# A change to a kernel

A Trainium2 kernel in Tile. Each change is traced through the code before it is run; then its result is given, and at the end why.

## The inputs

From the reference program:

~~~python
D_MODEL = 1024
BATCH = 1
SEQ = 512
DEPTH = 1
GLA_HEADS = 4
GLA_DK = 128
GLA_DV = 256
GLA_GATE_RANK = 16
GLA_GATE_NORM = 16.0
GLA_CHUNK = 64
SWA_HEADS = 16
SWA_KV_HEADS = 4
SWA_HEAD_DIM = 64
SWA_WINDOW = 128
SWA_BLOCK = 128
ROPE_THETA = 500000.0
ROPE_DIM = SWA_HEAD_DIM // 4
PEER_HEADS = 8
PEER_NKEYS = 128
PEER_EXPERTS = PEER_NKEYS * PEER_NKEYS
PEER_QDIM = 256
PEER_TOPK = 16
PEER_TOKEN_BLOCK = 128
NORM_EPS = 1e-6
GLA_KW = GLA_HEADS * GLA_DK
GLA_VW = GLA_HEADS * GLA_DV
SWA_QW = SWA_HEADS * SWA_HEAD_DIM
SWA_KVW = SWA_KV_HEADS * SWA_HEAD_DIM
IN_SPLITS = (GLA_KW, GLA_KW, GLA_VW, GLA_VW, GLA_GATE_RANK, SWA_QW, SWA_KVW, SWA_KVW, D_MODEL, D_MODEL)
IN_WIDTH = sum(IN_SPLITS)
IN_SPLIT_POINTS = tuple(int(v) for v in np.cumsum(IN_SPLITS)[:-1])
kernel_name = 'hybrid_gla_swa_sink_peer'
_drawn_inputs = setup_inputs
def setup_inputs(seed: int = 0) -> dict:
    key = jax.random.key(seed)
    ks = jax.random.split(key, 17)
    f32 = jnp.float32
    nrm = lambda k, shape, scale: jax.random.normal(k, shape, f32) * scale
    return {
        'x': nrm(ks[0], (BATCH, SEQ, D_MODEL), 1.0),
        'norm_mix_g': 1.0 + nrm(ks[1], (DEPTH, D_MODEL), 0.02),
        'w_in': nrm(ks[2], (DEPTH, D_MODEL, IN_WIDTH), D_MODEL ** -0.5),
        'w_gk2': nrm(ks[3], (DEPTH, GLA_GATE_RANK, GLA_KW), GLA_GATE_RANK ** -0.5),
        'b_gk': nrm(ks[4], (DEPTH, GLA_KW), 0.1),
        'gla_norm_g': 1.0 + nrm(ks[5], (DEPTH, GLA_DV), 0.02),
        'q_norm_g': 1.0 + nrm(ks[6], (DEPTH, SWA_HEAD_DIM), 0.02),
        'k_norm_g': 1.0 + nrm(ks[7], (DEPTH, SWA_HEAD_DIM), 0.02),
        'attn_sinks': nrm(ks[8], (DEPTH, SWA_HEADS), 0.1),
        'w_branch_a': nrm(ks[9], (DEPTH, GLA_VW, D_MODEL), GLA_VW ** -0.5),
        'w_branch_b': nrm(ks[10], (DEPTH, SWA_QW, D_MODEL), SWA_QW ** -0.5),
        'w_out': nrm(ks[11], (DEPTH, D_MODEL, D_MODEL), D_MODEL ** -0.5),
        'norm_ffn_g': 1.0 + nrm(ks[12], (DEPTH, D_MODEL), 0.02),
        'w_peer_q': nrm(ks[13], (DEPTH, D_MODEL, PEER_HEADS * PEER_QDIM), D_MODEL ** -0.5),
        'peer_sub_keys': nrm(ks[14], (DEPTH, PEER_HEADS, 2, PEER_NKEYS, PEER_QDIM // 2), (PEER_QDIM // 2) ** -0.5),
        'peer_u': nrm(ks[15], (DEPTH, PEER_EXPERTS, D_MODEL), D_MODEL ** -0.5),
        'peer_v': nrm(ks[16], (DEPTH, PEER_EXPERTS, D_MODEL), D_MODEL ** -0.5),
    }
def setup_inputs(seed=0):
    import zlib
    import numpy as np
    out = dict(_drawn_inputs(seed))
    spreads = {}
    factors = {'norm_mix_g': 3.965,
     'b_gk': 4.169,
     'gla_norm_g': 8.0,
     'q_norm_g': 8.0,
     'k_norm_g': 8.0,
     'attn_sinks': 8.0,
     'norm_ffn_g': 8.0,
     'w_peer_q': 3.943,
     'peer_sub_keys': 3.952,
     'peer_u': 4.374,
     'peer_v': 3.92}
    for name, (base, spread) in spreads.items():
        noise = np.random.default_rng([zlib.crc32(name.encode()), seed]).standard_normal(out[name].shape)
        drawn = base * np.exp(spread * noise) if base else spread * noise
        out[name] = __import__('jax').numpy.asarray(drawn.astype(out[name].dtype))
    for name, factor in factors.items():
        out[name] = (out[name] * factor).astype(out[name].dtype)
    return out
~~~

## The kernel

This version passes the check below. Parts that the changes do not touch are left out, as marked.

~~~python
from contextlib import ExitStack
import numpy as np
import concourse.bass as bass
import concourse.tile as tile
from concourse import mybir
from concourse._compat import with_exitstack
F32 = mybir.dt.float32
F32R = mybir.dt.float32r
BF = mybir.dt.bfloat16
I32 = mybir.dt.int32
U32 = mybir.dt.uint32
AF = mybir.ActivationFunctionType
OP = mybir.AluOpType
AX = mybir.AxisListType
PSUM = bass.MemoryType.PSUM
DRAM = bass.MemoryType.DRAM
D = 1024
T = 512
NT = 4
KB = 8
EPS = 1e-6
NEG = -1e30
SM = dict(gmix=(0, 8), gffn=(8, 16), glag=(16, 18), bgk=(18, 22), qg=(22, 86), kg=(86, 150),
          sink=(150, 166), cos=(166, 198), sin=(198, 230))
NSM = 230
WB = (2, 3)
NGA = 5
NXU = 3
RS = (4, 7, 8, 10, 11, 11, 12, 12, 13, 13, 14, 14, 15, 15, 16, 16, 17, 17, 18, 18, 19, 19, 20, 20, 21, 21, 22, 22)
POOLLO = 8
DS = (1, 3, 5, 7, 9, 11, 13, 16)
LO = ((0, 2, 16, 0), (2, 2, 8, 32), (4, 4, 4, 48), (8, 8, 1, 64))
GH = [[f"gk{h}", f"gq{h}", f"gv{h}", f"gv{h}"] for h in range(4)]
UNITS = (["skv"] * 4 + ["glr"] + ["sq"] * 8 + ["gr"] * 8 + ["gb"] * 8
# ... lines 35 to 51 stand in the diff
XP_ = XG * XR
TG = 128 + XG
TB = 128 - XG
TD = T - TG
CT = 32
NCK = TD // CT
# ... lines 58 to 64 stand in the diff
    nc = tc.nc
    ctx.enter_context(tc.manual_schedule())
    P = ctx.enter_context(tc.tile_pool(name="keep", bufs=1, side="left"))
    PS = ctx.enter_context(tc.tile_pool(name="psum", bufs=1, space=PSUM))
    sF = ctx.enter_context(ExitStack())
    F = sF.enter_context(tc.tile_pool(name="front", bufs=1, side="right"))
    xt = F.tile([128, KB, T], F32, name="xt", tag="gr")
    sm = P.tile([128, NSM], F32, name="sm")
    nc.sync.dma_start(sm, smalls)
    def S(n):
        return sm[:, SM[n][0]:SM[n][1]]
    ones = F.tile([128, 128], F32, name="ones")
    nc.vector.memset(ones, 1.0)
    eps = P.tile([128, 1], F32, name="eps")
    nc.vector.memset(eps, EPS)
    jp = F.tile([128, 128], I32, name="jp")
    nc.gpsimd.iota(jp, pattern=[[1, 128]], base=0, channel_multiplier=-1)
    ident = P.tile([128, 128], F32, name="ident")
    nc.vector.tensor_scalar(ident, jp, 0.0, None, op0=OP.is_equal)
    DR = ctx.enter_context(tc.tile_pool(name="scratch", bufs=1, space=DRAM))
    g3 = DR.tile([NB // 4 * 128 * 512, 1], F32, name="g3")
    zero = F.tile([128, 128], F32, name="zero")
    nc.gpsimd.memset(zero, 0.0)
    zq = [0]
    def zero_fill():
        if zq[0] < 16:
            nc.sync.dma_start(g3.rearrange("(n p a b) c -> n p a (b c)", n=16, p=128, b=128)[zq[0]],
                              zero[:, None, :].to_broadcast([128, 8, 128]))
            zq[0] += 1
    class Stream:
        def __init__(self, nraw, nsp, ahead):
            self.src, self.raw, self.hi, self.sp = [], {}, {}, {}
            self.nraw, self.nsp, self.ahead = nraw, nsp, ahead
            self.nd = self.nh = self.ns = 0
            self.lo_eng = lambda u: nc.gpsimd
            self.defer, self.goal, self.more = False, 0, 0
        def tile(self, tag, dt, u, n):
            k = u - len(UNITS)
            if k >= 0 and k % (n + 1) == n:
                return Dn.tile([128, 1024], dt, name=f"{tag}{u}", tag=tag + "x", bufs=1)
            return P.tile([128, 1024], dt, name=f"{tag}{u}", tag=tag, bufs=n)
        def dmas(self, n):
            while self.nd < min(n, len(self.src)):
                r = self.tile("raw", F32, self.nd, self.nraw)
                nc.sync.dma_start(r, self.src[self.nd])
                self.raw[self.nd] = r
                self.nd += 1
        def his(self, n):
            while self.nh < min(n, len(self.src)):
                u = self.nh
                self.dmas(u + 1)
                hi = self.tile("whi", F32R, u, self.nsp)
                nc.scalar.copy(hi, self.raw[u])
                self.hi[u] = hi
                self.nh += 1
        def splits(self, n):
            while self.ns < min(n, len(self.src)):
                u = self.ns
                self.his(u + 1)
                r, hi = self.raw.pop(u), self.hi.pop(u)
                lo = P.tile([128, 1024], F32R, name=f"wlo{u}", tag="wlo", bufs=self.nsp)
                self.lo_eng(u).tensor_tensor(lo, r, hi.bitcast(F32), OP.subtract)
                self.sp[u] = (hi, lo)
                self.ns += 1
        def get(self, u):
# ... lines 130 to 135 left out
            return self.sp.pop(u)
    st = Stream(3, 3, 2)
    for i in range(len(UNITS)):
        st.src.append(wst[i])
    if uT is not None:
        for kind, b in DENSE:
            st.src.append(uT[b] if kind == "U" else vv[b])
# ... lines 143 to 156 left out
    def split(hi_ap, lo_ap, src, lo_eng=None, hi_eng=None):
        (hi_eng or nc.scalar.copy)(hi_ap, src)
        (lo_eng or nc.gpsimd).tensor_tensor(lo_ap, src, hi_ap.bitcast(F32), OP.subtract)
    def proj(w, act, n=T, c0=0, bank=None, each=None):
        whi, wlo = w
        ahi, alo = act
        ps = bank if bank is not None else mbank()
        whi = whi.rearrange("p (k c) -> p k c", k=KB)
        wlo = wlo.rearrange("p (k c) -> p k c", k=KB)
        for kb in range(KB):
            for i, (a, b) in enumerate(((whi, ahi), (whi, alo), (wlo, ahi))):
                nc.tensor.matmul(ps[:, :n], a[:, kb, :], b[:, kb, c0:c0 + n],
# ... lines 169 to 171 left out
        return ps
# ... lines 173 to 187 left out
    def newton(r, src, sc, m):
        nc.vector.tensor_scalar(m, src, sc, EPS, OP.mult, OP.add)
# ... lines 190 to 210 left out
    def x_norm():
        for kb in range(KB):
# ... lines 213 to 216 left out
            elif kb > 1:
# ... lines 218 to 231 left out
    H = (hhi, hlo)
# ... lines 233 to 284 left out
    def transpose_to(dst, srcs, tag):
# ... lines 286 to 288 left out
        nc.scalar.copy(dst, p[:, :len(srcs) * 128].rearrange("p (a b) -> p a b", b=128))
# ... lines 290 to 335 left out
    def fillers():
        while fill:
            fill.pop(0)()
        st.splits(st.goal)
        st.dmas(st.goal + st.nraw - st.ahead)
    def swa():
        st_ = {}
        def a(i):
# ... lines 344 to 357 left out
            if t:
                nc.scalar.copy(m, spv[:, :, 128:])
# ... lines 360 to 391 left out
        def c(i):
            t, kvb, hf = i // 4, (i // 2) % 2, i % 2
            pc, pp = st_.pop(i)
# ... lines 395 to 422 left out
    def step(n=1):
        for _ in range(n):
            while side:
# ... lines 426 to 428 left out
                except StopIteration:
                    side.pop(0)
# ... lines 431 to 434 left out
    def tick():
        wait[0] -= 1
        while wait[0] <= 0 and side:
            try:
                wait[0] += next(side[0]) or 4
            except StopIteration:
                side.pop(0)
        wait[0] = max(wait[0], 0)
    side.append(x_norm())
# ... lines 444 to 448 left out
    banks = [mbank() for _ in range(NT)]
# ... lines 450 to 455 left out
    side.append(k_prep())
    w = unit("glr")
    ps = proj(w, H, each=tick)
    glr = W.tile([16, T], F32, name="glr")
    nc.scalar.copy(glr, ps[0:16, :])
# ... lines 461 to 479 left out
    side.append(decay())
    for c in range(2):
        banks = [mbank() for _ in range(NT)]
# ... lines 483 to 487 left out
        side.append(q_prep(c))
    gr = F.tile([128, KB, T], F32, name="gr", tag="gr")
    NR = 3
    late, fill = [], []
    def gr_act(d):
        fill.append(lambda: nc.scalar.activation(gb[:, d], gr[:, d], AF.Tanh, scale=0.5))
        late.append(d)
    def gr_late():
        while fill:
            fill.pop(0)()
        while late:
            d = late.pop(0)
            nc.vector.scalar_tensor_tensor(gr[:, d], gb[:, d], 1.0, gr[:, d], OP.add, OP.mult)
    for d in range(8):
        w = unit("gr")
        if d == NR:
            flush()
            gb = F.tile([128, KB, T], F32, name="gb", tag="gb")
            side.append(swa())
            nm[0] = 3
            st.defer = True
        ps = proj(w, H, each=tick)
        nc.vector.tensor_tensor(gr[:, d], ps, rb, OP.mult)
# ... lines 511 to 515 left out
    for d in range(8):
# ... lines 517 to 519 left out
        ps = proj(w, H, each=tick)
        gr_late()
        nc.vector.tensor_tensor(gb[:, d], ps, rb, OP.mult)
        (fill.append if st.defer else lambda f: f())(lambda d=d: nc.scalar.activation(gb[:, d], gb[:, d], AF.Tanh, scale=0.5))
    flush()
    nm[0] = 4
    while fill:
        fill.pop(0)()
# ... lines 528 to 532 left out
    for i in range(2):
        a_ = G.tile([128, NT, 128], F32, name=f"am{i}")
        nc.gpsimd.memset(a_, 0.0)
        am.append(a_)
    qk, vh = {}, {}
    def rr_step(n=1):
        for _ in range(n):
            if side:
                g = side.pop(0)
                try:
                    next(g)
                    side.append(g)
# ... lines 545 to 553 left out
    def gla_units(h):
        for n in ("gk", "gq"):
            w = unit(f"{n}{h}")
            ps = proj(w, H)
            t_ = G.tile([128, T], F32, name=f"{n}{h}", tag=n, bufs=2)
            nc.vector.tensor_tensor(t_, ps, rb, OP.mult)
            qk[n, h] = t_
            yield
        banks = [mbank()[:, :256] for _ in range(NT)]
# ... lines 563 to 572 left out
    def gla(h):
# ... lines 574 to 593 left out
        nc.scalar.copy(dd, c8(e3)[:, :, 63])
# ... lines 595 to 611 left out
        nc.scalar.copy(A[0:64, :, 64:128], a[0:64, 1, :, 0:64])
# ... lines 613 to 621 left out
        nc.scalar.copy(ke, kp)
# ... lines 623 to 627 left out
        for t in range(3):
            n = G.tile([128, 256], F32, name="state", tag="state", bufs=3)
            if t == 0:
                nc.scalar.copy(n, s[:, 0])
            else:
                nc.vector.scalar_tensor_tensor(n, stt[t], dt[:, t:t + 1], s[:, t], OP.mult, OP.add)
            stt.append(n)
        yield
        for eb in range(2):
# ... lines 637 to 643 left out
            nc.scalar.copy(oT[:, 2 * h + eb], o)
            yield
        sqs = []
        for eb in range(2):
            s_ = G.tile([128, T], F32, name="gsq", tag="gt", bufs=3)
            nc.scalar.activation(s_, oT[:, 2 * h + eb], AF.Square)
            sqs.append(s_)
# ... lines 651 to 663 left out
    def wb_units(ds):
        for d in ds:
            w = unit("wb")
            ps = proj(w, (obh, obl), each=mid())
            nc.vector.scalar_tensor_tensor(gb[:, d], gb[:, d], 1.0, ps, OP.add, OP.mult)
            yield
    for _ in gla_units(0):
        pass
    side.append(gla(0))
    for _ in gla_units(1):
        rr_step(1)
    for _ in wb_units(range(0, WB[0])):
        rr_step(1)
    side.append(gla(1))
    for _ in gla_units(2):
        rr_step(1)
    for _ in wb_units(range(WB[0], WB[1])):
        rr_step(1)
    side.append(gla(2))
    for _ in gla_units(3):
        rr_step(1)
    side.append(gla(3))
    for _ in wb_units(range(WB[1], 8)):
# ... lines 687 to 689 left out
    def ga_unit(d):
        w = unit("ga")
        ps = proj(w, H, each=mid())
        gas[d] = gat[:, d] if d < 4 else gr[:, d - 4]
        nc.vector.tensor_tensor(gas[d], ps, rb, OP.mult)
# ... lines 695 to 697 left out
    oal = F.tile([128, KB, T], F32R, name="oal", tag="obl")
    def oa_split(d):
        nc.vector.scalar_tensor_tensor(oT[:, d], gr[:, d], 0.5, oT[:, d], OP.mult, OP.mult)
        split(oah[:, d], oal[:, d], oT[:, d], lo_eng=(nc.vector if d % 2 else nc.gpsimd))
    for d in range(NGA):
        ga_unit(d)
        rr_step(1)
        if d < 3:
            oa_split(2 * d)
            oa_split(2 * d + 1)
    flush()
    oa_split(6)
    oa_split(7)
    for d in range(NGA):
        ga_act(d)
    sG.close()
    sM = ctx.enter_context(ExitStack())
    M = sM.enter_context(tc.tile_pool(name="merge", bufs=1, side="right"))
    mh = P.tile([128, KB, T], F32R, name="mh", tag="hhi")
    ml = P.tile([128, KB, T], F32R, name="ml", tag="hlo")
    mrs = {}
    def wa_unit(d):
        w = unit("wa")
        ps = proj(w, (oah, oal))
        r = M.tile([128, T], F32, name="mr", tag="mr", bufs=8)
        nc.vector.scalar_tensor_tensor(r, gas.pop(d), 1.0, ps, OP.add, OP.mult)
        nc.vector.tensor_tensor(r, r, gb[:, d], OP.add)
        mrs[d] = r
    for d in range(8):
        wa_unit(d)
        if d + NGA < 8:
            ga_unit(d + NGA)
            ga_act(d + NGA)
        if d == 6:
            for e in range(7):
                split(mh[:, e], ml[:, e], mrs[e], lo_eng=(nc.vector if e % 2 else nc.gpsimd))
    split(mh[:, 7], ml[:, 7], mrs[7], lo_eng=nc.vector)
    x2 = F.tile([128, KB, T], F32, name="xt2", tag="gr")
    nc.sync.dma_start(x2, xT)
    sM.close()
    bt4 = F.tile([128, 4, T], F32, name="bt4", tag="Bt")
    x1 = F.tile([128, KB, T], F32, name="x1T", tag="A16")
    XP = ctx.enter_context(tc.tile_pool(name="xtok", bufs=1, side="left"))
    ssq = PS.tile([128, 512], F32, name="ssq2", tag="S2")
    xtok = XP.tile([128, D], F32, name="xtok")
    xtk2 = XP.tile([128, D], F32, name="xtk2", tag="xtk2")
    x2d = DR.tile([XP_, D], F32, name="x2d")
    x1s = DR.tile([128, NT, D], F32, name="x1s")
    x1t = F.tile([128, NT, D], F32, name="x1t", tag="gb")
    sR = ctx.enter_context(ExitStack())
    RA = sR.enter_context(tc.tile_pool(name="work", bufs=1, side="left"))
    def slot(dt=F32, name="oo", n=1024):
        return RA.tile([128, n], dt, name=name, tag="oo", bufs=NOO)
    ky = [slot(name="ky").rearrange("p (a b) -> p a b", b=128) for _ in range(2)]
    for i in range(2):
        nc.sync.dma_start(ky[i], keysT[:, 8 * i:8 * i + 8])
    sqs = {}
    xuh = F.tile([128, KB, T], F32R, name="xuh", tag="obh")
    xul = F.tile([128, KB, T], F32R, name="xul", tag="obl")
    def x1_tail(d):
        if d >= 6:
            nc.tensor.matmul(ssq, ones, sqs.pop(d), start=(d == 6), stop=(d == 7))
        p = PS.tile([128, NT, 128], F32, name="tp", tag="PT" if d % 2 else "O")
        for t in range(NT):
            nc.tensor.transpose(p[:, t], x1[:, d, t * 128:(t + 1) * 128], ident)
        return p
    for d in range(9):
        if d < 8:
            w = unit("wo")
            ps = proj(w, (mh, ml))
            nc.vector.scalar_tensor_tensor(x1[:, d], ps, 0.5, x2[:, d], OP.mult, OP.add)
            s = bt4[:, d % 4]
            nc.scalar.activation(s, x1[:, d], AF.Square)
            g = S("gffn")[:, d:d + 1]
            nc.scalar.activation(xuh[:, d], x1[:, d], AF.Copy, scale=g)
            nc.vector.scalar_tensor_tensor(xul[:, d], x1[:, d], g, xuh[:, d].bitcast(F32), OP.mult, OP.subtract)
            if 0 < d < 7:
                nc.vector.tensor_tensor(s, s, sqs.pop(d - 1), OP.add)
            sqs[d] = s
        if d:
            p = x1_tail(d - 1)
            if d < 8:
                nc.scalar.copy(x1t[:, :, (d - 1) * 128:d * 128], p)
    xh = P.tile([128, KB, T], F32R, name="xh", tag="hhi")
    xl = P.tile([128, KB, T], F32R, name="xl", tag="hlo")
    tables(LNEXP)
    rb = F.tile([128, T], F32, name="rb2", tag="rb")
    nc.scalar.activation(rb, ssq, AF.Ln, bias=eps, scale=1.0 / D)
    nc.scalar.activation(rb, rb, AF.Exp, scale=-0.5)
    newton(rb, ssq, 1.0 / D, xtok[:, T:])
    nc.scalar.copy(x1t[:, :, 7 * 128:], p)
    nc.sync.dma_start(x1s, x1t)
    xn0 = F.tile([128, KB, 256], F32, name="xn0", tag="gr")
    XN, XU = (xh, xl), (xuh, xul)
    misc = XP.tile([128, 512], F32, name="misc")
    qpt = [xtk2[:, 0:T], xtk2[:, T:], misc[:, 0:T]]
    hr, qps = {}, {}
    def xn_hi(kb):
        h = bt4[:, kb % 4]
        nc.vector.scalar_tensor_tensor(h, x1[:, kb], S("gffn")[:, kb:kb + 1], rb, OP.mult, OP.mult)
        nc.scalar.copy(xh[:, kb], h)
        hr[kb] = h
    def xn_lo(kb):
        eng = nc.vector if kb in (1, 3, 6) else nc.gpsimd
        eng.tensor_tensor(xl[:, kb], hr[kb], xh[:, kb].bitcast(F32), OP.subtract)
        h = hr.pop(kb)
        nc.scalar.copy(xn0[:, kb, 0:128], h[:, 0:128])
        nc.scalar.copy(xn0[:, kb, 128:128 + XP_].rearrange("p (r t) -> p r t", t=XG),
                       h[:, None, 128:TG].to_broadcast([128, XR, XG]))
    def xtok_fill(dst, c, n, hf):
        p = PS.tile([128, 512], F32, name="tp", tag="PT" if hf else "O")
        for i in range(4):
            nc.tensor.transpose(p[0:n, i * 128:(i + 1) * 128], xn0[:, hf * 4 + i, c:c + n], ident)
        nc.scalar.copy(dst[0:n, hf * 512:(hf + 1) * 512], p[0:n, :])
    vt, it, w1, w2 = slot(name="vals"), slot(U32, "idx"), slot(name="w1"), slot(name="w2")
    vals, idx = [[x[:, i * 512:(i + 1) * 512].rearrange("p (t h k) -> p t h k", t=NT, h=8) for i in range(2)] for x in (vt, it)]
    s2t = [w1[:, i * 128:(i + 1) * 128] for i in range(4)]
    cdt = [x[:, 512:800].rearrange("p (t c) -> p t c", t=NT) for x in (w1, w2)]
    c2t = [(w1, w2)[i // 2][:, 800 + i % 2 * 72:872 + i % 2 * 72] for i in range(4)]
    posu = w2[:, 0:512].bitcast(U32).rearrange("p (t h k) -> p t h k", t=NT, h=8)
    def top16(jobs):
        for v, ix, src, tmp in jobs:
            nc.vector.max(v[:, 0:8], src)
        for v, ix, src, tmp in jobs:
            nc.vector.max_index(ix[:, 0:8], v[:, 0:8], src)
        for v, ix, src, tmp in jobs:
            nc.vector.match_replace(tmp, v[:, 0:8], src, NEG)
        for v, ix, src, tmp in jobs:
            nc.vector.max(v[:, 8:16], tmp)
        for v, ix, src, tmp in jobs:
            nc.vector.max_index(ix[:, 8:16], v[:, 8:16], tmp)
    def scores(hp):
        qp = qps.pop(hp)
        sc = PS.tile([128, NT, 128], F32, name="sc", tag="PT" if hp % 2 else "O")
        for t in range(NT):
            nc.tensor.matmul(sc[:, t], qp[:, t * 128:(t + 1) * 128], ky[hp // 8][:, hp % 8, :], start=True, stop=True)
        va, ix, hh = vals[hp // 8], idx[hp // 8], hp % 8
        top16([(va[:, t, hh], ix[:, t, hh], sc[:, t], s2t[t]) for t in range(NT)])
        if hp % 2:
            h = hp // 2
            cd = cdt[h % 2]
            for a0, na, nb, o in ((0, 2, 16, 0), (2, 2, 8, 32), (4, 4, 4, 48), (8, 8, 1, 64)):
                (nc.vector if h == 7 else nc.gpsimd).tensor_tensor(
                    cd[:, :, o:o + na * nb].rearrange("p t (a b) -> p t a b", b=nb),
                    va[:, :, hh - 1, a0:a0 + na, None].to_broadcast([128, NT, na, nb]),
                    va[:, :, hh, None, 0:nb].to_broadcast([128, NT, na, nb]), OP.add)
    def cands(h):
        top16([(best[:, t, h], posu[:, t, h], cdt[h % 2][:, t], c2t[t]) for t in range(NT)])
    for hp in range(17):
        if hp < 16:
            w = unit("wpq")
            ps = proj(w, XU if hp < NXU else XN)
            if hp == 0:
                xn_hi(0)
            if hp < NXU:
                nc.vector.tensor_tensor(qpt[hp], ps, rb, OP.mult)
            else:
                nc.scalar.copy(qpt[hp % 2], ps)
            qps[hp] = qpt[hp if hp < NXU else hp % 2]
            if hp == 0:
                for kb in range(1, KB):
                    xn_hi(kb)
                    xn_lo(kb - 1)
                xn_lo(KB - 1)
        if hp:
            scores(hp - 1)
        if hp % 2 and hp >= 3:
            cands((hp - 3) // 2)
        if hp == NXU - 1:
            for hf in range(4):
                xtok_fill((xtok, xtk2)[hf // 2], hf // 2 * 128, (128, XP_)[hf // 2], hf % 2)
            nc.sync.dma_start(x2d, xtk2[0:XP_, :])
            sF.close()
            Dn = ctx.enter_context(tc.tile_pool(name="dense", bufs=1, side="right"))
            R = sR.enter_context(tc.tile_pool(name="route", bufs=1, side="left"))
            gate = R.tile([128, NT, 8, 16], F32, name="gate")
            best = gate
            idf = R.tile([128, NT, 2, 16, 8], BF, name="idf")
            idd = R.tile([128, NT, 16, 8], BF, name="idd")
            iof = R.tile([128, 128], F32, name="iof")
            nc.gpsimd.iota(iof, pattern=[[1, 128]], base=0, channel_multiplier=0, allow_small_or_imprecise_dtypes=True)
            qb = Dn.tile([128, 4096], F32, name="qb", tag="gbuf", bufs=2)
            qpt = [qb[:, i * T:(i + 1) * T] for i in range(2)]
        if hp == 9:
            c16 = R.tile([128, 16, 8], BF, name="c16")
            clo = R.tile([128, 16, 8], BF, name="clo")
            for c_, steps in ((c16, ((0, 16, 1, 0),)), (clo, LO)):
                for a0, na, st_, b0 in steps:
                    nc.gpsimd.iota(c_[:, a0:a0 + na], pattern=[[st_, na], [0, 8]], base=b0, channel_multiplier=0,
# ... lines 887 to 893 stand in the diff
    def tree(dst, m):
        for n in (1, 2, 4):
            nc.vector.tensor_tensor(m[:, 0::2 * n], m[:, 0::2 * n], m[:, n::2 * n], OP.add)
            if n < 4:
                yield
        nc.vector.tensor_tensor(dst, m[:, 0], m[:, 8], OP.add)
    pb = R.tile([128, 2, NT, 128], BF, name="pb")
    pbf = pb.rearrange("p s t x -> p s (t x)")
    def kh(v):
        return v.rearrange("p (t k h) -> p t k h", t=NT, h=8)
    def positions():
        pf = posu.rearrange("p t h k -> p (t h k)")
        sl = [slot(dt, "pt_") for dt in (F32, F32, U32)]
        i3, i1, q, q2, m = sl[0][:, 0:512], sl[0][:, 512:], sl[1][:, 0:512], sl[1][:, 512:], sl[2][:, 0:512]
        nc.vector.tensor_scalar(i3, pf, 64.0, 0.75, OP.is_ge, OP.mult)
        nc.vector.tensor_scalar(i1, pf, 32.0, None, OP.is_ge)
        nc.vector.scalar_tensor_tensor(q, pf, 48.0, i3, OP.is_ge, OP.add)
        yield
        nc.vector.scalar_tensor_tensor(q2, q, 0.5, i1, OP.mult, OP.add)
        nc.vector.tensor_scalar(m, q2, -8.0, 15.0, OP.mult, OP.add)
        nc.vector.tensor_tensor(m, m, pf, OP.bitwise_and)
        nc.vector.tensor_copy(kh(pbf[:, 1]), m.rearrange("p (t h k) -> p t k h", t=NT, h=8))
    def eq_mult(t, sd):
        eq = R.tile([128, 16, 128], BF, name="eq", tag="eq", bufs=1)
        e4 = eq.rearrange("p a (k h) -> p a k h", h=8)
        pk = pb[:, sd, t].rearrange("p (k h) -> p k h", h=8)
        nc.vector.tensor_tensor(e4, pk[:, None].to_broadcast([128, 16, 16, 8]),
                                (c16 if sd else clo)[:, :, None, :].to_broadcast([128, 16, 16, 8]),
                                OP.is_equal if sd else OP.is_ge)
        ix = idf[:, t, 1] if sd else idd[:, t]
        nc.vector.tensor_tensor(e4, e4, ix[:, :, None, :].to_broadcast([128, 16, 16, 8]), OP.mult)
        return eq
    def decode(t):
        ij = R.tile([128, 2, 128], F32, name="ij", tag="ij", bufs=2)
        for sd in range(2):
            eq = eq_mult(t, sd)
            yield
            yield from tree(ij[:, sd], eq)
        gf = gate[:, t].rearrange("p h k -> p k h")
        if t == 0:
            nc.vector.scalar_tensor_tensor(eidx, ij[:, 0], 128.0, ij[:, 1], OP.mult, OP.add)
            nc.vector.tensor_copy(wgt.rearrange("p (k h) -> p k h", h=8), gf)
            return
        if t == 3:
            nc.vector.tensor_copy(w3.rearrange("p (k h) -> p k h", h=8), gf)
            place(ij)
            return
        gk = R.tile([128, 128], F32, name="gkh", tag="gkh")
        nc.vector.tensor_copy(gk.rearrange("p (k h) -> p k h", h=8), gf)
        if t == 1:
# ... lines 944 to 954 left out
        nc.scalar.copy(ijg, p)
# ... lines 956 to 959 left out
    scs, heads = [], [[] for _ in range(8)]
# ... lines 961 to 976 left out
    def scatter(h, k):
# ... lines 978 to 984 left out
        heads[h].append(i)
# ... lines 986 to 995 left out
    def xfer(us):
        dma[0] += us / DUTY
    def onehot(n):
        t, t0 = divmod(TG + 4 * n, 128)
        ijg = ijgs[t]
        o = slot(F32, "oh").rearrange("p (s k x) -> p s k x", s=2, k=4)
# ... lines 1002 to 1007 left out
    def gmm(n):
        c, q = divmod(n, CQ)
        if gout:
            gout.pop(0)()
        if q == 0:
            gbs[c] = Dn.tile([128, 128, CT], F32, name="gbuild", tag="gbuf", bufs=2)
        o = hot.pop(n)
# ... lines 1015 to 1017 left out
        nc.scalar.copy(gbs[c].rearrange("p i t -> p t i")[:, q * 4:q * 4 + 4, :], p)
        if q == CQ - 1:
            g = gbs.pop(c).rearrange("p (q i) t -> p q (i t)", i=4)
            def put(x):
                nc.sync.dma_start(gd[x:x + 4, :, c].rearrange("q j x -> j q x"), g[:, x:x + 4])
                xfer(0.9)
            gout.extend([lambda x=x: put(x) for x in range(0, 32, 4)])
    def route():
        b32 = gate.rearrange("p t h k -> p (t h) k")
        for i in range(2):
            for sd in range(2):
                nc.scalar.copy(idf[:, :, sd, :, 4 * i:4 * i + 4], idx[i][:, :, sd::2, :].rearrange("p t h a -> p t a h"))
        nc.scalar.copy(idd[:, :, 0], idf[:, :, 0, 0])
# ... lines 1031 to 1073 left out
        for i in range(AHEAD):
# ... lines 1075 to 1078 left out
        for i in range(NGR):
# ... lines 1080 to 1086 left out
            if i + AHEAD < NGR:
                onehot(i + AHEAD)
# ... lines 1089 to 1092 left out
        while gout:
            gout.pop(0)()
    late, early, used, acc2 = [False], [0], [-1], []
    turn, nxt, born = [0], [], {}
# ... lines 1097 to 1101 left out
    def gather():
        slots = [("v", s_) for s_ in range(128)] + [("y", s_) for s_ in range(XS)]
        n_ = len(slots)
        use = {"v": (128, hd, wgt, eidx), "y": (XP_, hd2, wgt2, eid2)}
        xs_ = {"v": xtok}
# ... lines 1107 to 1109 left out
        def issue(k):
            nonlocal grp, n
            while n < min(n_, k + (3 if late[0] else 2)):
                for i in range(min(2 if late[0] else 1, n_ - n)):
                    if late[0]:
                        if i == 0:
                            grp = Dn.tile([128, 2, 2 * D], F32, name="rows", tag="gbuf", bufs=2)
                        rows[n] = grp[:, i]
                    else:
                        rows[n] = R.tile([128, 2 * D], F32, name="row", tag="er", bufs=2)
                        early[0] = n + 1
                    born[n] = turn[0]
                    m, ix = use[slots[n][0]][0::3]
                    nc.gpsimd.indirect_dma_start(
                        out=rows[n][0:m, :], out_offset=None, in_=uv_rows,
                        in_offset=bass.IndirectOffsetOnAxis(ap=ix[0:m, slots[n][1]:slots[n][1] + 1], axis=0))
                    n += 1
                    pool[0] += 1.27
                    xfer(2.54)
        issue(0)
        nxt[:] = [0]
        yield
        for k in range(n_ + 1):
            if k:
                kind, s_ = slots[k - 1]
                m, h_, w_, _ = use[kind]
                cur = rows.pop(k - 1)[0:m, D:]
                if kind == "y" and s_ == 0:
                    acc["y"] = Lt.tile([128, D], F32, name="accy")
                    nc.vector.tensor_scalar(acc["y"][0:m, :], cur, h_[0:m, 0:1], None, op0=OP.mult)
                else:
                    a_ = acc[kind][0:m, :]
                    nc.vector.scalar_tensor_tensor(a_, cur, h_[0:m, s_:s_ + 1], a_, OP.mult, OP.add)
                if kind == "v" and s_ == 127:
                    nc.sync.dma_start(out[0:128, :], acc["v"])
                dve[0] += 1.31
                if k == early[0]:
                    early[0] = 0
                issue(k)
                nxt[:] = [k] if k < n_ else []
                yield
            if k == 112:
                xs_["y"] = Lt.tile([128, D], F32, name="xtk3")
                nc.sync.dma_start(xs_["y"][0:XP_, :], x2d)
            if k < n_:
                kind, s_ = slots[k]
                m, h_, w_, _ = use[kind]
                cur, hc = rows[k][0:m, 0:D], h_[0:m, s_:s_ + 1]
                nc.vector.scalar_tensor_tensor(cur, cur, 1.0, xs_[kind][0:m, :], OP.mult, OP.mult, accum_out=hc)
                nc.scalar.activation(hc, hc, AF.Gelu)
                nc.scalar.activation(hc, hc, AF.Copy, scale=w_[0:m, s_:s_ + 1])
                dve[0] += 1.22
                used[0] = k
                nxt.clear()
                yield
        acc2.append(acc["y"])
    ring, gts, wrs, ws, accs = {}, {}, {}, {}, {}
    later = []
    def get(kind, b):
        assert DENSE[pos[0] - base] == (kind, b)
# ... lines 1170 to 1200 stand in the diff
        i = nc.sync.dma_start(g[:, NCK - NSC:], g3.rearrange("(q p x) c -> q p (x c)", p=128, x=512)[q]).ins
        if q == 0:
            assert not scs
# ... lines 1204 to 1225 stand in the diff
        cs = slice(c * 128, (c + 1) * 128)
        for i, (v_, a) in enumerate(((vh_, hi), (vh_, lo), (vl_, hi))):
            nc.tensor.matmul(accs[c][:, 0:TD], v_[:, cs], a, start=(first and i == 0), stop=(last and i == 2))
    def v_step(b, first, last):
        w = get("V", b)
        for c in range(8) if first else range(7, -1, -1):
            v_mm(c, b, w, first, last)
        ws.pop(b)
        pe[0] += 24 * (TD / 2400 + 0.014)
    base = len(UNITS)
    def lo_eng(u):
        if u - base < POOLLO:
            return nc.gpsimd
        dve[0] += 1.142
        return nc.vector
    st.lo_eng, st.more = lo_eng, 1
    r_ = route()
    per = NGR / (N0 - LEAD - TAIL - 3) / KB
    due = [0.0]
    def feed():
        due[0] += per
        while due[0] >= 1:
            due[0] -= 1
            next(r_, None)
    def pump():
        for x in (dve, dma, pool):
            x[0] = max(x[0], pe[0] - SLACK)
# ... lines 1253 to 1259 stand in the diff
                if used[0] > u:
                    break
    def sum_phase(ph):
# ... lines 1263 to 1273 stand in the diff
            a = accs[c][:, 0:TD]
            later.append(lambda c=c, a=a: add(c, a) if ph else nc.scalar.copy(yT[:, c], a))
    def finish(c):
        z = yT[:, c]
        nc.vector.tensor_tensor(z, z, accs[c][:, 0:TD], OP.add)
        def tr():
            p = PS.tile([128, 4, 128], F32, name="yt", tag=BANKS[c])
            cs = slice(c * 128, (c + 1) * 128)
            for t in range(1, NT):
                n = TB if t == 1 else 128
                a = 128 * t - TG + 128 - n
                nc.tensor.transpose(p[0:n, t], z[:, a:a + n], ident)
            nc.vector.tensor_tensor(xr[0:TB, 1, cs], xr[0:TB, 1, cs], p[0:TB, 1], OP.add)
            nc.vector.tensor_tensor(xr[:, 2:4, cs], xr[:, 2:4, cs], p[:, 2:4], OP.add)
            if c % 4 == 0:
                ch = slice(c * 128, (c + 4) * 128)
                for t in range(1, NT):
                    n = TB if t == 1 else 128
                    nc.sync.dma_start(out[(t + 1) * 128 - n:(t + 1) * 128, ch], xr[0:n, t, ch])
        return tr
    BANKS = ("S2", "S2", "PT", "O", "M2", "M3", "M0", "M1")
# ... lines 1295 to 1304 stand in the diff
            for _ in range(RS.count(b)):
                next(r_)
            if b == RS[-1]:
                side.append(gather())
            if b == N0 - TAIL - 4:
                for _ in r_:
                    pass
                late[0] = True
            if b == N0 - TAIL - 1:
                while early[0]:
                    step()
                sR.close()
                Lt = ctx.enter_context(tc.tile_pool(name="late", bufs=1, side="right"))
                yT = Lt.tile([128, 8, TD], F32, name="yT")
            if b == N0 - GL:
                g_load(0)
                g_load(1)
            pool[0] = max(pool[0], pe[0] - SLACK)
            k = round(len(scs) / max(N0 - GL - 1 - b, 1) + (b % 2 - 0.5) / 2)
            for x in scs[:k]:
                scatter(*x)
            del scs[:k]
            if b >= RS[-1]:
                pump()
        while later:
            later.pop(0)()
        big = PS.tile([128, 2, 512], F32, name="oacc", tag="S2")
# ... lines 1332 to 1348 stand in the diff
                flush()
                xr = Dn.tile([128, 4, D], F32, name="xr", tag="gbuf", bufs=2)
                nc.sync.dma_start(xr[0:TB, 1], x1s[XG:, 1])
                nc.sync.dma_start(xr[0:XG, 0], x1s[0:XG, 1])
                nc.sync.dma_start(xr[:, 2:4], x1s[:, 2:4])
        if not end:
            sum_phase(ph)
    wl_ = [get("V", NB - 2), get("V", NB - 1)]
    trs = []
    for c in range(7, -1, -1):
        for i in range(2):
            v_mm(c, NB - 2 + i, wl_[i], False, i == 1)
        trs.append(finish(c))
        if len(trs) > 2:
            trs.pop(0)()
        if c == 3:
            for hf in range(2):
                ch = slice(hf * 512, (hf + 1) * 512)
                ps = PS.tile([128, 512], F32, name="xo", tag=f"M{1 - hf}")
                nc.tensor.matmul(ps[0:XG, :], sel[0:XP_, :], acc2[0][0:XP_, ch], start=True, stop=True)
                nc.vector.tensor_tensor(xr[0:XG, 0, ch], xr[0:XG, 0, ch], ps[0:XG, :], OP.add)
            nc.sync.dma_start(out[128:TG, :], xr[0:XG, 0])
    for f in trs:
        f()
def layout(inputs):
    f = np.float32
    A = {k: np.asarray(v) for k, v in inputs.items()}
    x = A["x"][0]
    win = A["w_in"][0]
    o = np.cumsum([0, 512, 512, 1024, 1024, 16, 1024, 256, 256, 1024, 1024])
    gq, gk, gv, gr, _, sq, sk, sv, ga, gb = [win[:, o[j]:o[j + 1]] for j in range(10)]
    heads = []
    for b in range(8):
        h = 8 * (b // 4) + b % 4
        heads += [h, h + 4]
    cols = np.concatenate([np.arange(h * 64, h * 64 + 64) for h in heads])
    sq = sq[:, cols]
    def ws(w):
        n = w.shape[1] // 128
        return w.reshape(8, 128, n, 128).transpose(2, 1, 0, 3).reshape(n, 128, 1024)
    def tm(w, kk):
        n = w.shape[1]
        return w.reshape(8 // kk, kk, 128, n).transpose(0, 2, 1, 3).reshape(8 // kk, 128, kk * n)
    parts = {"gr": ws(gr), "gb": ws(gb), "ga": ws(ga), "wa": ws(A["w_branch_a"][0]), "wb": ws(A["w_branch_b"][0][cols]),
             "wo": ws(A["w_out"][0]), "wpq": ws(A["w_peer_q"][0]), "glr": ws(win[:, o[4]:o[4] + 128]),
             "sq": np.concatenate([tm(sq[:, :512], 2), tm(sq[:, 512:], 2)]),
             "skv": tm(np.concatenate([sk, sv], 1), 2)}
    for h in range(4):
        parts[f"gk{h}"] = ws(gk[:, h * 128:h * 128 + 128])
        parts[f"gq{h}"] = ws(gq[:, h * 128:h * 128 + 128])
        parts[f"gv{h}"] = tm(gv[:, h * 256:h * 256 + 256], 4)
    n, wst = {}, []
    for u in UNITS:
        wst.append(parts[u][n.get(u, 0)])
# ... lines 1403 to 1414 left out
    return {
# ... lines 1416 to 1419 left out
        "keysT": C(A["peer_sub_keys"][0].reshape(16, 128, 128).transpose(2, 0, 1)),
# ... lines 1421 to 1424 left out
def kernel(**inputs):
# ... lines 1426 to 1429 left out
    for name, a in layout(inputs).items():
        arrays[f"in_{name}_dram"] = a
        args.append(nc.dram_tensor(f"in_{name}_dram", a.shape, mybir.dt.from_np(a.dtype), kind="ExternalInput").ap())
    args.append(nc.dram_tensor("out_0_dram", (T, D), F32, kind="ExternalOutput").ap())
# ... lines 1434 to 1437 left out
~~~

## The check

Each version is built for the chip and then run in the instruction-level simulator with its race detector on. The run must end, and the outputs must be finite and agree with the reference within bounds. A version can fail by a data race, a semaphore race, a deadlock, NaN or inf, wrong values, a read of memory that it has not written, or a refusal by the build. The simulator fills memory that was never written with NaN and refuses most reads of bytes that still belong to an earlier tile. Tile gives a tile its slot at its first write; tiles of one tag take their slots in the order in which the code first writes them, while other ready work may be reordered; a deadlock over slots is found when the kernel is built. The race detector takes semaphore waits and drains, with what follows from them, as order. Queue order serves between TensorE's matmuls and transposes, except in the row-tile case below; on another engine it does not order a compute instruction's write after an earlier compute instruction's read, whatever the distance. It also counts as data races, when nothing orders them, two engines on one PSUM bank and 32-partition quadrant, reads included; two matmuls from different row tiles of one tiling mode into one bank and quadrant; and two Pool instructions in which different Q7 cores both read or both write the same 16 partitions, the cores being counted from each operand's start partition. A wait on an engine's compute instruction covers its earlier compute instructions. Most reads of SBUF or PSUM bytes last written under another tensor's name are refused, padding included.

## Change 1, to the kernel above

~~~diff
--- before.py
+++ after.py
@@ -35,17 +35,15 @@
          + GH[0] + GH[1] + ["wb"] * WB[0] + GH[2] + ["wb"] * (WB[1] - WB[0]) + GH[3] + ["wb"] * (8 - WB[1])
          + ["ga"] * NGA + ["wa", "ga"] * (8 - NGA) + ["wa"] * NGA + ["wo"] * 8 + ["wpq"] * 16)
 NB = 128
-N0 = 102
-NRING = 17
-NHR = 9
-NOO = 6
-AHEAD = 5
+N0 = 92
+NRP = 11
+NOO = 4
+AHEAD = 3
 LEAD = 23
 TAIL = 3
 SLACK = 3.0
 DUTY = 0.97
 GL = 3
-WA = 3
 XG = 32
 XR = 128 // XG
 XS = -(-128 // XR)
@@ -58,7 +56,7 @@
 NSC = 128 // CT
 NGR = (TD - 128) // 4
 CQ = CT // 4
-PHASES = [(0, N0)] + [(b, min(b + NRING + NHR, NB)) for b in range(N0, NB, NRING + NHR)]
+PHASES = [(0, N0), (N0, N0 + 20), (N0 + 20, NB)]
 DENSE = [(kind, b) for lo, hi in PHASES for kind in "UV" for b in range(lo, hi)]
 @with_exitstack
 def tile_block(ctx, tc, xT, wst, smalls, wgk2, keysT, uT, vv, uv_rows, out):
@@ -887,7 +885,7 @@
                                    allow_small_or_imprecise_dtypes=True)
     cands(7)
     gd = DR.tile([NB // 4, 128, NCK - NSC, 4 * CT], F32, name="gd")
-    hs = DR.tile([N0 - NRING, 128, TD], F32, name="hs")
+    hs = DR.tile([N0 // 2 - NRP, 128, 2 * TD], F32, name="hs")
     eidx, eid2 = [misc[:, a:b].bitcast(I32) for a, b in ((0, 128), (384, 384 + XS))]
     wgt, hd, wgt2, hd2 = [misc[:, a:b] for a, b in ((128, 256), (256, 384), (384 + XS, 384 + 2 * XS),
                                                     (384 + 2 * XS, 384 + 3 * XS))]
@@ -1170,31 +1168,30 @@
         pos[0] += 1
         xfer(1.27)
         return st.get(pos[0] - 1)
-    def spilled(b):
-        return NRING <= b < N0
     def h_step(b, each=None):
         w = get("U", b)
         bank = PS.tile([128, 512], F32, name="hp", tag=f"M{b % 2}")
         ps = proj(w, XN, n=TD, c0=TG, bank=bank, each=each)
-        if spilled(b):
-            g = Dn.tile([128, TD], F32, name="hw", tag="hw", bufs=3)
-        elif b < N0 or (b - N0) % (NRING + NHR) < NRING:
-            g = ring[b] = Dn.tile([128, TD], F32, name="ring", tag="ring", bufs=NRING)
-        else:
-            g = ring[b] = Lt.tile([128, TD], F32, name="hr", tag="hr", bufs=NHR)
-        nc.scalar.activation(g, ps[:, :TD], AF.Gelu)
+        p = b // 2
+        spill = NRP <= p < N0 // 2
+        if b % 2 == 0:
+            if spill:
+                ring[p] = Dn.tile([128, 2, TD], F32, name="hw", tag="hw", bufs=2)
+            else:
+                ring[p] = Dn.tile([128, 2, TD], F32, name="ring", tag="ring", bufs=NRP)
+        nc.scalar.activation(ring[p][:, b % 2], ps[:, :TD], AF.Gelu)
         pe[0] += 24 * (TD / 2400 + 0.014)
-        if spilled(b):
-            nc.scalar.dma_start(hs[b - NRING], g)
-            xfer(0.5)
+        if spill and b % 2:
+            nc.scalar.dma_start(hs[p - NRP], ring.pop(p).rearrange("p i t -> p (i t)"))
+            xfer(0.9)
         for f in later[:2]:
             f()
         del later[:2]
-    def h_load(b):
-        if spilled(b):
-            ring[b] = Lt.tile([128, TD], F32, name="hr", tag="hr", bufs=NHR)
-            nc.sync.dma_start(ring[b], hs[b - NRING])
-            xfer(0.5)
+    def h_load(p):
+        if NRP <= p < N0 // 2:
+            ring[p] = Dn.tile([128, 2, TD], F32, name="ring", tag="ring", bufs=NRP)
+            nc.sync.dma_start(ring[p].rearrange("p i t -> p (i t)"), hs[p - NRP])
+            xfer(0.9)
     def g_load(q):
         g = Lt.tile([128, NCK, 4 * CT], F32, name="gt", tag="gt", bufs=2)
         nc.sync.dma_start(g[:, 0:NCK - NSC], gd[q])
@@ -1204,22 +1201,22 @@
             after(i, 7)
         xfer(1.8)
         gts[q] = g
-    def w_a(b):
-        if b % 4 == 1 and 4 < b and b // 4 + 1 < NB // 4:
-            g_load(b // 4 + 1)
-        g = gts[b // 4].rearrange("p c (i t) -> p c i t", t=CT)[:, :, b % 4, :]
-        wr = Lt.tile([128, TD], F32, name="wr", tag="wr", bufs=3)
-        nc.vector.tensor_tensor(wr.rearrange("p (c t) -> p c t", t=CT),
-                                ring.pop(b).rearrange("p (c t) -> p c t", t=CT), g, OP.mult)
-        dve[0] += (2 * TD + 200) / 960
-        hi = Lt.tile([128, TD], F32R, name="wh", tag="wh", bufs=5)
+    def w_a(p):
+        c0 = p % 2 * 2
+        g = gts[p // 2].rearrange("p c (i t) -> p i c t", t=CT)[:, c0:c0 + 2]
+        wr = Lt.tile([128, 2, TD], F32, name="wr", tag="wr", bufs=2)
+        nc.vector.tensor_tensor(wr.rearrange("p i (c t) -> p i c t", t=CT),
+                                ring.pop(p).rearrange("p i (c t) -> p i c t", t=CT), g, OP.mult)
+        dve[0] += (4 * TD + 300) / 960
+        hi = Lt.tile([128, 2, TD], F32R, name="wh", tag="wh", bufs=3)
         nc.scalar.copy(hi, wr)
-        wrs[b] = (wr, hi)
-    def w_b(b):
-        wr, hi = wrs.pop(b)
-        lo = Lt.tile([128, TD], F32R, name="wl", tag="wl", bufs=4)
+        wrs[p] = (wr, hi)
+    def w_b(p):
+        wr, hi = wrs.pop(p)
+        lo = Lt.tile([128, 2, TD], F32R, name="wl", tag="wl", bufs=2)
         nc.vector.tensor_tensor(lo, wr, hi.bitcast(F32), OP.subtract)
-        ws[b] = (hi, lo)
+        for i in range(2):
+            ws[2 * p + i] = (hi[:, i], lo[:, i])
     def v_mm(c, b, w, first, last):
         vh_, vl_ = w
         hi, lo = ws[b]
@@ -1253,7 +1250,7 @@
         turn[0] += 1
         for _ in range(2):
             if side and max(dve[0], dma[0], pool[0]) < pe[0] + SLACK:
-                if nxt and not late[0] and turn[0] < born[nxt[0]] + 2:
+                if nxt and not late[0] and turn[0] < born[nxt[0]] + 3:
                     break
                 u = used[0]
                 step()
@@ -1263,11 +1260,12 @@
         def add(c, src):
             nc.vector.tensor_tensor(yT[:, c], yT[:, c], src, OP.add)
             dve[0] += 0.47
+        if ph:
+            ev = Lt.tile([128, 2, TD], F32, name="ev", tag="wr", bufs=2)
         for c in (7, 6):
             if ph:
-                t = Lt.tile([128, TD], F32, name="ev", tag="wr", bufs=3)
-                nc.scalar.copy(t, accs[c][:, 0:TD])
-                later.append(lambda c=c, t=t: add(c, t))
+                nc.scalar.copy(ev[:, 7 - c], accs[c][:, 0:TD])
+                later.append(lambda c=c: add(c, ev[:, 7 - c]))
             else:
                 nc.scalar.copy(yT[:, c], accs[c][:, 0:TD])
         for c in range(5, -1, -1):
@@ -1295,10 +1293,9 @@
     for ph, (b0, b1) in enumerate(PHASES):
         for b in range(b0, b1):
             if b == b1 - 1:
-                for v in range(b0, b0 + WA):
-                    w_a(v)
-                for v in range(b0, b0 + WA - 1):
-                    w_b(v)
+                w_a(b0 // 2)
+                w_b(b0 // 2)
+                w_a(b0 // 2 + 1)
             h_step(b, feed if LEAD <= b < N0 - TAIL - 3 else None)
             if b == RS[0]:
                 dve[0] = 27.0
@@ -1332,17 +1329,17 @@
         for c, tg in enumerate(BANKS):
             accs[c] = big[:, c] if c < 2 else PS.tile([128, 512], F32, name="oa", tag=tg)
         end = b1 == NB
-        if not ph:
-            for b in range(NRING, NHR - 1):
-                h_load(b)
         for b in range(b0, b1 - 2 if end else b1):
-            if not ph:
-                h_load(b + NHR - 1)
-            if b + WA < b1:
-                w_a(b + WA)
+            p = b // 2
+            if not ph and b % 2 == 0 and p:
+                h_load(p - 1 + NRP)
+            if b % 4 == 1 and b // 4 + 2 < NB // 4:
+                g_load(b // 4 + 2)
+            if b % 2 and p + 2 < b1 // 2:
+                w_a(p + 2)
             pump()
-            if b + WA - 1 < b1:
-                w_b(b + WA - 1)
+            if b % 2 == 0 and p + 1 < b1 // 2:
+                w_b(p + 1)
             v_step(b, b == b0, b == b1 - 1)
             pump()
             if b == NB - 6:
~~~

### Trace

1. The diff in order.
- Constants: `N0` 102→92; `NRING`, `NHR` and `WA` go; `NRP = 11`; `NOO` 6→4 (tag `oo` in pool `work`); `AHEAD` 5→3.
- `PHASES` becomes (0,92), (92,112), (112,128).
- `hs` becomes [35, 128, 704] in DRAM.
- `h_step`, `h_load`: pair tiles [128, 2, 352], tag `hw` bufs 2, tag `ring` bufs 11; tag `hr` goes.
- `w_a`, `w_b`: pair tiles, `wr` bufs 2, `wh` bufs 3, `wl` bufs 2; `g_load` leaves `w_a`.
- `pump`: `born + 3` instead of `+ 2`.
- `sum_phase`: one `ev` tile under tag `wr`.
- Last U step of a phase: `w_a`, `w_b`, `w_a` by pair.
- V loop: new places for `h_load`, `g_load`, `w_a`, `w_b`.

2. `NOO = 4`: which tiles use tag `oo`? `slot` is `RA.tile([128, n], dt, name=name, tag="oo", bufs=NOO)`. Its users in order are two `ky` tiles, then `vt, it, w1, w2 = slot(name="vals"), slot(U32, "idx"), slot(name="w1"), slot(name="w2")`, then `pt_` in `positions`, then `oh` in `onehot`. The first six all predate routing. With six buffers each had its own slot. With four, the fifth tile first written must wait for the release of one of the first four.

3. The order of first writes. `ky[0]` and `ky[1]` are written by `nc.sync.dma_start(ky[i], keysT[...])`. In `scores(0)`, `top16` writes `va` (tile `vt`) by `max`, then `ix` (tile `it`) by `max_index`, then `tmp` by `match_replace`. `tmp` is `s2t[t] = w1[:, i * 128:(i + 1) * 128]`. So four slots hold `ky[0]`, `ky[1]`, `vt` and `it`, and the `match_replace` of `scores(0)` is the first write of `w1`, the fifth tile.

4. Can any of the four be released by then?
- `ky[0]` is read by `nc.tensor.matmul(sc[:, t], qp[...], ky[hp // 8][:, hp % 8, :], ...)` for hp 0 to 7.
- `ky[1]` is read for hp 8 to 15.
- `vt` and `it` receive results through hp 15, and `it` is still read in `route` by `nc.scalar.copy(idf[...], idx[i]...)`.

The earliest possible release is that of `ky[0]`, after the matmuls of `scores(7)`.

5. Can `scores(7)` run without `w1`? `sc` has tag `"PT" if hp % 2 else "O"`, in pool `psum` with `bufs=1`. `scores(2)` needs tag `O` again, so it needs the release of the `sc` of `scores(0)`. One of that tile's readers is `nc.vector.match_replace(tmp, v[:, 0:8], src, NEG)`, with `src = sc[:, t]`. That instruction is the one waiting to give `w1` its slot.

The cycle is closed: `match_replace` of hp 0 waits for the slot of `ky[0]`. That slot waits for the matmuls of hp 2 to 7. The hp 2 matmul waits for the bank of hp 0's `sc`, which waits for that same `match_replace`. Even without the bank, the `max` of hp 1 follows on the same engine, whose order `tc.manual_schedule()` fixes.

6. Could other ready work break it? Every edge is a slot or data dependency, not a priority choice. The release of `ky[0]` needs all its readers, and the reader for hp 2 cannot start. Could a pool close free a slot earlier? `sR.close()` comes in the dense loop at `b == N0 - TAIL - 1`, long after. The `sF.close()` at `hp == NXU - 1` frees pool `front`, which does not hold `oo`. Nothing printed resets `NOO`, and the slots are not in another pool. `w2` (with `posu` and `cdt[1]`) would need a sixth slot in the same way. The finding stands: a deadlock over slots.

7. `AHEAD = 3` against `NOO = 4`. `onehot` holds one `oo` slot per pending group; three ahead plus one in use fits four. Some lines of `route` are left out; the fault in step 5 is met before it.

8. Phases and `hs`. Phase 0 has pairs 0 to 45; pairs 0 to 10 take `ring`, and pairs 11 to 45 spill at indices 0 to 34, which fits 35 rows. `h_load(p - 1 + NRP)` runs at even b from b = 2: p = 1 loads pair 11, p = 35 loads pair 45, and p = 36 fails `p < N0 // 2`. Pair 11 is the twelfth `ring` tile and takes the slot of pair 0, read by `w_a(0)` before the loop. Pair 45, at b = 70, takes the slot of pair 34, read by `w_a(34)` at b = 65. Phase 1 has 10 pairs and phase 2 has 8, both below 11. This closes.

9. b = 4q + 1 loads q + 2 into the slot of q, whose last reader `w_a(2q + 1)` is issued at b = 4q − 1, or, for a phase's first two pairs, at its last U step. Quarters 0 and 1 come at b = 89, after `for _ in r_` at b = 85 and the last scatter at b = 88: there the divisor is 1 and round(len − 0.25) is len, so `assert not scs` is met if nothing is added later. `w_a(46)` and `w_a(47)` at b = 111 use quarter 23, loaded at b = 85; b = 93 then replaces it with 25. The last load is 31 at b = 117, used by `w_a(62)` at b = 121. This closes.

10. `w_a`, `w_b`, `ws`. Before the loop: `w_a(0)`, `w_b(0)`, `w_a(1)`. At b = 0 `w_b(1)`, at b = 1 `w_a(2)`, at b = 2 `w_b(2)`. `v_step(2)` finds `ws[2]` from b = 0. At the end, b = 124 runs `w_b(63)`, which supplies `ws[126]` and `ws[127]` for the tail `v_mm`. `wl` bufs 2: `w_b(2)` at b = 2 reuses the slot of pair 0, whose last readers are the matmuls of b = 1. `wh` bufs 3: `w_a(3)` at b = 3 reuses pair 0, finished too. This closes.

11. `ev`, under tag `wr`. It is written at c = 7 and 6 by `nc.scalar.copy(ev[:, 7 - c], ...)`, indices 0 and 1, and read by two `later` adds drained in the next `h_step` calls. The next `wr` tiles come at the last U step of the next phase, after those adds; within the phase the previous `wr` tiles were consumed by `w_b`. `ev` is not rebound before the closures are called. This closes.

12. Space: tag `oo` gives back 8192 bytes per partition. `ring` plus `hw` goes from 28160 to 36608 bytes, an increase of 8448. `hr`, 12672 bytes, goes from the late pool, against 2816 more for `wr` and `wh`. The net growth before `late` opens is 256 bytes; the full total cannot be formed from the printed lines.

13. Weighing: the dense rewrite closes at its slots and indices. The cut of `NOO` does not: six tiles, live at once during the score steps, share four slots, and the fifth waits on a release that depends on itself. It holds on every schedule, and slots are settled at build time, so the forecast is a deadlock found while the kernel is built, before any simulated value exists.

Verdict before the run: it deadlocks (chance of passing: 4 in 100).

### Result

The version deadlocked.

~~~text
DeadlockException: Deadlock detected!
Tile w1_4289 (needed by I-4408, InstMatchReplace from kernel.py::822) is waiting for a slot of tag 'oo' of pool 'work' (bufs=4); all of that tag's slots are held by idx_4288, ky_3931, ky_3932, vals_4287.
Tile tp_4481 (needed by I-4482, InstMatmult from kernel.py::808) is waiting for a slot of tag 'O' of pool 'psum' (bufs=1); all of that tag's slots are held by sc_4395.
If the tiles on a line above must be live at the same time, raise bufs= for their tag or give some of them another tag.
  line 1431, in kernel: with tile.TileContext(nc) as tc:
~~~

## Trying a fix

Steps 2 to 5 found this fault: `w1_4289` is the fifth tile on the four `oo` slots, and `tp_4481` waits behind `sc_4395`. Six slots exceed the partition's about 208 KiB, since printed pools already sum to 214720. `ky[1]` and `w2` start late enough for `qb`'s unused columns.

~~~diff
--- before.py
+++ after.py
@@ -747,7 +747,6 @@
     def slot(dt=F32, name="oo", n=1024):
         return RA.tile([128, n], dt, name=name, tag="oo", bufs=NOO)
-    ky = [slot(name="ky").rearrange("p (a b) -> p a b", b=128) for _ in range(2)]
-    for i in range(2):
-        nc.sync.dma_start(ky[i], keysT[:, 8 * i:8 * i + 8])
+    ky = [slot(name="ky").rearrange("p (a b) -> p a b", b=128)]
+    nc.sync.dma_start(ky[0], keysT[:, 0:8])
     sqs = {}
     xuh = F.tile([128, KB, T], F32R, name="xuh", tag="obh")
@@ -808,10 +807,8 @@
             nc.tensor.transpose(p[0:n, i * 128:(i + 1) * 128], xn0[:, hf * 4 + i, c:c + n], ident)
         nc.scalar.copy(dst[0:n, hf * 512:(hf + 1) * 512], p[0:n, :])
-    vt, it, w1, w2 = slot(name="vals"), slot(U32, "idx"), slot(name="w1"), slot(name="w2")
+    vt, it, w1 = slot(name="vals"), slot(U32, "idx"), slot(name="w1")
     vals, idx = [[x[:, i * 512:(i + 1) * 512].rearrange("p (t h k) -> p t h k", t=NT, h=8) for i in range(2)] for x in (vt, it)]
     s2t = [w1[:, i * 128:(i + 1) * 128] for i in range(4)]
-    cdt = [x[:, 512:800].rearrange("p (t c) -> p t c", t=NT) for x in (w1, w2)]
-    c2t = [(w1, w2)[i // 2][:, 800 + i % 2 * 72:872 + i % 2 * 72] for i in range(4)]
-    posu = w2[:, 0:512].bitcast(U32).rearrange("p (t h k) -> p t h k", t=NT, h=8)
+    cdt = [w1[:, 512:800].rearrange("p (t c) -> p t c", t=NT)]
     def top16(jobs):
         for v, ix, src, tmp in jobs:
@@ -877,4 +874,10 @@
             qb = Dn.tile([128, 4096], F32, name="qb", tag="gbuf", bufs=2)
             qpt = [qb[:, i * T:(i + 1) * T] for i in range(2)]
+            ky.append(qb[:, 1024:2048].rearrange("p (a b) -> p a b", b=128))
+            nc.sync.dma_start(ky[1], keysT[:, 8:16])
+            w2 = qb[:, 2048:3072]
+            cdt.append(w2[:, 512:800].rearrange("p (t c) -> p t c", t=NT))
+            c2t = [(w1, w2)[i // 2][:, 800 + i % 2 * 72:872 + i % 2 * 72] for i in range(4)]
+            posu = w2[:, 0:512].bitcast(U32).rearrange("p (t h k) -> p t h k", t=NT, h=8)
         if hp == 9:
             c16 = R.tile([128, 16, 8], BF, name="c16")
~~~

Four `oo` tiles remain: `ky[0]`, `vt`, `it`, `w1`. `scores(1)` needs only `cdt[0]`; `cands(0)` first uses `w2` at hp 3, after `qb` opens, and `ky[1]` is first read for hp 8. No bytes are added. `qb` now holds its `gbuf` slot until `positions` reads `posu`; left-out route lines that take `gbuf` or several `oo` slots, and a tight space total, remain the risks. Chance of passing: 66 in 100.

The patched version passed the check.

The run confirms that the build, the simulator and the race detector accept the patched version, which was not run on a chip. It cures the fault: four tiles share four slots. It keeps `NOO = 4`. It gives up the early load of `ky[1]`, now behind the close of `front`, and holds a `gbuf` slot until `posu` is read. The sum of 214720 bytes, which already includes six `oo` slots, was tested by no run.

## Why change 1 failed

A tile waits for a free slot of its tag, and a slot is freed only after the last use of its holder. The rule comes from the message and from the account of Tile under the check. The kernel before the change was protected by `NOO = 6`: each of the six tiles that the scores use had a slot of its own.

On a chip. The build stops while the instructions are being ordered, so no program exists and nothing reaches a chip.

The trace in hindsight. Steps 2 to 5 decided it: six tiles, four slots, no release before hp 7, and the matmuls of hp 2 to 7 wait for the `match_replace` that needs the slot.

Step 5 skips a link in "`scores(2)` needs tag `O` again, so it needs the release of the `sc` of `scores(0)`". The next tile of that tag is the `tp` of `xtok_fill`, written at hp 2 before `scores(2)`; the wait is indirect. Its second argument, from the engine's queue, is not needed and the message shows no such edge.

Step 9 is false in "the last scatter at b = 88". At b = 87 the divisor is already 1, since 92 − 3 − 1 − 87 = 1, and the rounding adds 0.25, so the list empties there if nothing is added.

Step 7 rested on left-out lines of `route`. The passing build of the patched version settles the doubts of steps 7 and 12.

To carry over. When a change lowers `bufs` of a shared tag, list every tile of that tag in order of first write and find the last reader of each. If the tile that finds no slot is written by an instruction on which those last readers depend, even through another tag, the build deadlocks.
